# A change to a kernel

A Trainium2 kernel in raw Bass. Each change is traced through the code before it is run; then its result is given, and at the end why.

## The inputs

From the reference program:

~~~python
D_MODEL = 1024
BATCH = 1
SEQ = 1024
DEPTH = 2
N_MEM = 256
HEAD_DIM = 64
FOX_HEADS = 8
RET_HEADS = 4
MEM_HEADS = 4
FOX_W = FOX_HEADS * HEAD_DIM
RET_W = RET_HEADS * HEAD_DIM
MEM_W = MEM_HEADS * HEAD_DIM
D_MIX = FOX_W + RET_W + MEM_W
Q_BLOCK = 128
RET_CHUNK = 128
ROPE_BASE = 10000.0
EPS = 1e-6
SPLIT_SIZES = [FOX_W, FOX_W, FOX_W, FOX_W, FOX_HEADS, RET_W, RET_W, RET_W, RET_W, MEM_W, MEM_W]
D_IN = sum(SPLIT_SIZES)
SPLIT_OFFSETS = [int(o) for o in np.cumsum(SPLIT_SIZES)[:-1]]
kernel_name = "hybrid_fox_retnet_memxattn_trunk"
_drawn_inputs = setup_inputs
def setup_inputs(seed: int = 0) -> dict:
    key = jax.random.key(seed)
    ks = jax.random.split(key, 10)
    f32 = jnp.float32
    x = jax.random.normal(ks[0], (BATCH, SEQ, D_MODEL), f32)
    mem = jax.random.normal(ks[1], (BATCH, N_MEM, D_MODEL), f32)
    w_in = jax.random.normal(ks[2], (DEPTH, D_MODEL, D_IN), f32) * D_MODEL ** -0.5
    b_f = jnp.linspace(1.0, 5.0, FOX_HEADS, dtype=f32)[None, :] + 0.1 * jax.random.normal(ks[3], (DEPTH, FOX_HEADS), f32)
    w_out = jax.random.normal(ks[4], (DEPTH, D_MIX, D_MODEL), f32) * D_MIX ** -0.5
    w_mem_kv = jax.random.normal(ks[5], (DEPTH, D_MODEL, 2 * MEM_W), f32) * D_MODEL ** -0.5
    pre_norm = 1.0 + 0.02 * jax.random.normal(ks[6], (DEPTH, D_MODEL), f32)
    post_norm = 1.0 + 0.02 * jax.random.normal(ks[7], (DEPTH, D_MODEL), f32)
    mem_norm = 1.0 + 0.02 * jax.random.normal(ks[8], (DEPTH, D_MODEL), f32)
    return {"x": x, "mem": mem, "w_in": w_in, "b_f": b_f, "w_out": w_out,
            "w_mem_kv": w_mem_kv, "pre_norm": pre_norm, "post_norm": post_norm,
            "mem_norm": mem_norm}
def setup_inputs(seed=0):
    import zlib
    import numpy as np
    out = dict(_drawn_inputs(seed))
    spreads = {}
    factors = {'mem_norm': 8.0}
    for name, (base, spread) in spreads.items():
        noise = np.random.default_rng([zlib.crc32(name.encode()), seed]).standard_normal(out[name].shape)
        drawn = base * np.exp(spread * noise) if base else spread * noise
        out[name] = __import__('jax').numpy.asarray(drawn.astype(out[name].dtype))
    for name, factor in factors.items():
        out[name] = (out[name] * factor).astype(out[name].dtype)
    return out
~~~

## The kernel

This version passes the check below. Parts that the changes do not touch are left out, as marked.

~~~python
from contextlib import ExitStack
import concourse.bass as bass
from concourse import mybir
F32 = mybir.dt.float32
F16 = mybir.dt.float16
BF16 = mybir.dt.bfloat16
I32 = mybir.dt.int32
ALU = mybir.AluOpType
ACT = mybir.ActivationFunctionType
AX = mybir.AxisListType
RMAX = bass.bass_isa.ReduceOp.max
P = 128
D = 1024
S = 1024
DEPTH = 2
HD = 64
N_MEM = 256
FOX, RET, MEM = 8, 4, 4
EPS = 1e-6
ND = D // P
NT = S // P
NMT = N_MEM // P
HALF = S // 512
FOX_W, RET_W, MEM_W = FOX * HD, RET * HD, MEM * HD
C_FF = 4 * FOX_W
C_RQ = C_FF + FOX
C_RK = C_RQ + RET_W
# ... lines 28 to 40 stand in the diff
for _n, _c in _USES:
    PJ[_n] = N_PJ
# ... lines 43 to 60 stand in the diff
CR = 2
def n_full(u):
# ... lines 63 to 69 stand in the diff
N_SPLIT = len(SPLIT)
NAT = [(PJ["mk"] + i, 8) for i in range(2)] + [(PJ["mq"] + i, 4) for i in range(4)] + \
      [(PJ["fq"] + i, 4) for i in range(8)] + [(PJ["fk"] + i, 8) for i in range(8)]
NAT_AT = {u: v for v, (u, _) in enumerate(NAT)}
NAT_LAYER = 16 * sum(n for v, (_, n) in enumerate(NAT) if v % 2 == 0)
assert NAT_LAYER == 16 * sum(n for v, (_, n) in enumerate(NAT) if v % 2 == 1)
# ... lines 76 to 81 stand in the diff
    ctx = ExitStack()
    with ctx:
        def sb(name, shape, dt=F32):
            return ctx.enter_context(nc.sbuf_tensor(name, shape, dt))
        def sem(name):
            return ctx.enter_context(nc.semaphore(name))
        hT = sb("hT", [P, 2, ND, S], F16)
# ... lines 89 to 91 left out
        cb = sb("cb", [P, 2, S])
        tp = sb("tp", [P, 3, S])
        pt = sb("pt", [P, 2, 2, S], F16)
# ... lines 95 to 110 left out
        rstd = sb("rstd", [P, N_SS])
        negh = sb("negh", [P, 4])
        ones1 = sb("ones1", [P, 1])
# ... lines 114 to 124 stand in the diff
        fo = sb("fo", [P, 2, NT])
        zeta_c, xi_c, dc_c = tab[:, 0:4], tab[:, 4:8], tab[:, 8:12]
        ident = tab[:, 12:140]
        ident_b, mask_b = msk[:, 0, :], msk[:, 1, :]
        def words(a, n, rows=P):
            return region[0:rows, a:a + n]
        xin = words(0, 8192).rearrange("p (t n) -> p t n", t=NT)
        memin = words(14336, 2048).rearrange("p (t n) -> p t n", t=NMT)
        rtab = words(0, 1024)
        cos_t, sin_t, decay_t = rtab[:, 0:256], rtab[:, 256:512], rtab[:, 512:1024]
        memT = words(12288, 2048).bitcast(F16).rearrange("p (a t n) -> p a t n", a=2, t=ND)
# ... lines 136 to 149 left out
        mqst = words(13056, 2048).bitcast(F16).rearrange("p (h n) -> p h n", h=MEM)
        mkst = words(15104, 1024).bitcast(F16).rearrange("p (h a n) -> p h a n", h=MEM, a=2)
        mvs = words(9728, 512).bitcast(F16).rearrange("p (a t n) -> p a t n", a=2, t=NMT)
        qst = words(0, 4096).bitcast(F16).rearrange("p (h n) -> p h n", h=FOX)
        kst = words(4096, 8192).bitcast(F16).rearrange("p (h a n) -> p h a n", h=FOX, a=2)
# ... lines 155 to 161 stand in the diff
        ret_a, ret_o, ret_kv = sp[:, 0, 0:512], sp[:, 0, 512:1024], sp[0:HD, 1, 0:256]
        def tr_bank(u):
            if TR_ATT <= u < TR_Y:
# ... lines 165 to 168 left out
        held = sem("held")
# ... lines 170 to 173 left out
        x_in = [sem(f"x_in{s}") for s in range(NT)]
        mem_in = sem("mem_in")
        rtab_in = sem("rtab_in")
# ... lines 177 to 182 stand in the diff
        gabs_ok = sem("gabs_ok")
        amax_p = sem("amax_p")
        amax_a = sem("amax_a")
# ... lines 186 to 189 left out
        rstd_ok = sem("rstd_ok")
        xh_ok = sem("xh_ok")
        pj_full = sem("pj_full")
        pj_hi = sem("pj_hi")
        pj_free = sem("pj_free")
        silu_ok = sem("silu_ok")
        tr_full = sem("tr_full")
        tr_hi = sem("tr_hi")
        tr_free = sem("tr_free")
# ... lines 199 to 213 left out
        s_free = sem("s_free")
        nm_ok = sem("nm_ok")
        p_ok = sem("p_ok")
        pv_done = sem("pv_done")
        ys_ok = sem("ys_ok")
        o_ok = sem("o_ok")
        out_ok = sem("out_ok")
        def chunk_src(l, c):
            width, c0, _ = CHUNKS[c]
            w = w_mkv if c == MKV else (w_out if c >= WO0 else w_in)
            return w.rearrange("l (p t) n -> l p t n", p=P)[l, :, :, c0:c0 + width]
        x_rows = x.rearrange("b (t p) d -> (b t) p d", p=P)
        mem_rows = mem.rearrange("b (t p) d -> (b t) p d", p=P)
# ... lines 227 to 235 stand in the diff
            def load_w(l, c):
                q.wait_ge(w_ok, l * NCH + c + 1)
                q.sem_inc(held, 1)
                q.dma_start(stage[:, :, 0:CHUNKS[c][0]], chunk_src(l, c)).then_inc(w_in_sb, 16)
            def spread(l, u, dst, k_like, head0, s0, n):
                slot = NAT_AT[u] % 2
                q.wait_ge(pj_free, l * N_PJ + u + 1 + CR)
                for b in range(2):
# ... lines 244 to 246 left out
                    if k_like:
                        for a, part in ((0, hi), (1, lo)):
                            for r in range(2):
                                q.dma_start(dst[HD * r:HD * r + HD, h, a, s0:s0 + n], part).then_inc(stk_in[slot], 16)
                    else:
                        q.dma_start(dst[0:HD, h, s0:s0 + n], hi).then_inc(stk_in[slot], 16)
                        q.dma_start(dst[HD:P, h, s0:s0 + n], lo).then_inc(stk_in[slot], 16)
            for s in range(NT):
# ... lines 255 to 276 stand in the diff
                load_w(l, FQ)
                load_w(l, FK)
                for i in range(8):
# ... lines 280 to 284 left out
                for h in range(2):
                    q.dma_start(cb[:, h, :], cdram[h].partition_broadcast(P)).then_inc(cb_in[h], 16)
                for i in range(8):
                    spread(l, PJ["fk"] + i, kst, True, 2 * (i // 2), 512 * (i % 2), 512)
# ... lines 289 to 311 stand in the diff
            pool.memset(negh[:], -0.5)
            pool.memset(msk[:], 0.0)
            pool.drain()
# ... lines 315 to 318 left out
            pool.drain()
            pool.memset(ones1[:], 1.0)
            pool.memset(gcol[:, G_ONE, :], 1.0).then_inc(consts, 1)
            def chunk_max(l, c):
                pool.wait_ge(amax_p, l * NCH + c + 1)
                pool.sem_inc(held, 1)
                pool.partition_all_reduce(amax[:], pmax[:], P, RMAX).then_inc(amax_a, 1)
            def inv_rms(l, j):
                pool.wait_ge(ss_ok, l * N_SS + j + 1)
                pool.sem_inc(held, 1)
                pool.tensor_scalar(msq[:, j:j + 1], ssq[:, j:j + 1], 1.0 / D, EPS, ALU.mult, ALU.add)
                pool.drain()
                pool.tensor_tensor(rstd[:, j:j + 1], msq[:, j:j + 1], negh[:, 0:1], ALU.pow).then_inc(rstd_ok, 1)
            pool.wait_ge(consts, 1)
            with pool.Fori(0, DEPTH) as l:
# ... lines 334 to 341 stand in the diff
                    pool.wait_ge(gss_ok, l * NT + s + 1)
                    pool.sem_inc(held, 1)
# ... lines 344 to 350 stand in the diff
        @block.scalar
        def _(act):
            def prep(l, c, k):
                if not 3 <= k <= 6:
                    return
                width, slot = CHUNKS[c][0], c % 2
                if k == 3:
                    act.wait_ge(w_scale, l * NCH + c + 1)
                    if c >= 2:
                        act.wait_ge(pj_full, l * N_FULL + n_full(LAST[c - 2] + 1))
                for dt in (2 * (k - 3), 2 * (k - 3) + 1):
                    last = act.activation(wp[:, slot, 0, dt, 0:width], stage[:, dt, 0:width], ACT.Copy,
                                          scale=gs[:, slot, dt:dt + 1])
                last.then_inc(w_hi, 1)
            def split_hi(l, u, dst, n):
                act.wait_ge(pj_full, l * N_FULL + n_full(u) + 1)
                if u in NAT_AT and NAT_AT[u] >= 2:
                    prev = NAT[NAT_AT[u] - 2][0]
                    act.wait_ge(stk_in[NAT_AT[u] % 2], l * NAT_LAYER + nat_count(prev))
                act.activation(dst, pj[:, u % 2, 0:n], ACT.Copy).then_inc(pj_hi, 1)
            def tr_split_hi(l, u, dst, shape_t):
                act.wait_ge(tr_full, l * N_TR + u + 1)
                n = shape_t * P
                src = tr_bank(u)[:, 0:n]
# ... lines 375 to 430 stand in the diff
                    prep(l, RZ, k)
                act.wait_ge(fa_ok, l + 1)
                act.activation(fabs[:], fabs[:], ACT.Exp, scale=-1.0).then_inc(fe_ok, 1)
                act.wait_ge(fe_ok, l + 1)
# ... lines 435 to 450 stand in the diff
                    prep(l, FK, i)
                for i in range(8):
                    u = PJ["fk"] + i
# ... lines 454 to 468 left out
                for s in range(NT):
                    j = NMT + NT + s
                    act.wait_ge(o_ok, l * NT + s + 1)
# ... lines 472 to 477 stand in the diff
                after_o = u - 1 in range(PJ["mo"], PJ["mo"] + MEM) or u - 1 in range(PJ["fo"], PJ["fo"] + FOX)
                pe.wait_ge(pj_free, l * N_PJ + u + (2 if after_o else 1))
            def rows_unit(l, u, c, lhs, t, c0, n, tiles=(0, ND)):
                if tiles[0] == 0:
                    open_unit(l, u)
                for dt in range(*tiles):
                    for a, b in ((0, 0), (0, 1), (1, 0)):
                        last = pe.matmul(pj[:, u % 2, 0:n], lhs[:, a, dt, t * P:t * P + P],
                                         wp[:, c % 2, b, dt, c0:c0 + n],
                                         start=(dt == 0 and a + b == 0), stop=(dt == ND - 1 and a == 1))
                if tiles[1] == ND:
                    last.then_inc(pj_full, 1)
            def cols_unit(l, u, c, rhs, e0, s0, n):
                open_unit(l, u)
                for dt in range(ND):
                    for a, b in ((0, 0), (0, 1), (1, 0)):
                        last = pe.matmul(pj[:, u % 2, 0:n], wp[:, c % 2, a, dt, e0:e0 + P],
                                         rhs[:, b, dt, s0:s0 + n],
                                         start=(dt == 0 and a + b == 0), stop=(dt == ND - 1 and a == 1))
                last.then_inc(pj_full, 1)
            def chunk_ready(l, c):
                pe.wait_ge(w_ok, l * NCH + c + 2)
            def transposes(l, u, srcs, rows=P):
                pe.wait_ge(tr_free, l * N_TR + u + (0 if TR_ATT <= u < TR_Y else 1))
                if rows != P:
                    pe.sem_inc(held, 1)
                for k, src in enumerate(srcs):
                    last = pe.transpose(tr_bank(u)[0:rows, k * P:k * P + P], src, ident)
                last.then_inc(tr_full, 1)
            def ret_out(l, s):
# ... lines 508 to 512 left out
                for h in range(RET):
                    e = slice(h * HD, h * HD + HD)
                    last = pe.matmul(ret_o[:, e], aT[:, r, h * P:h * P + P], rv[:, r, e], start=True, stop=True)
                if s > 0:
                    for h in range(RET):
                        e = slice(h * HD, h * HD + HD)
                        last = pe.matmul(ret_o[:, 256 + h * HD:256 + h * HD + HD], qkT[:, r, 0, h * P:h * P + P],
                                         state[:, r, e], start=True, stop=True)
                last.then_inc(ro_full, 1)
# ... lines 522 to 525 left out
            def ret_scores(l, s):
                r = s % 2
                pe.wait_ge(tr_free, l * N_TR + TR_RET + 2 * s + 2 + CR)
                for h in range(RET):
                    last = pe.matmul(ret_a[:, h * P:h * P + P], qkT[:, r, 1, h * P:h * P + P],
                                     qkT[:, r, 0, h * P:h * P + P], start=True, stop=True)
                last.then_inc(ra_full, 1)
                if s > 0:
                    pe.wait_ge(state_ok, l * NT + s)
                for h in range(RET):
                    e = slice(h * HD, h * HD + HD)
# ... lines 537 to 573 stand in the diff
                pe.wait_ge(pj_free, l * N_PJ + PJ["fo" if ITEMS[i0][0] else "mo"] + CR)
                pe.wait_ge(tr_free, l * N_TR + ITEM_TR[i0][0] + CR)
                item_scores(l, i0)
                item_scores(l, i0 + 1)
                for i in range(i0, end + 2):
# ... lines 579 to 582 left out
                    if i < end:
                        item_transposes(l, i)
# ... lines 585 to 601 stand in the diff
                chunk_ready(l, RKRV)
                for s in range(NT + 2):
# ... lines 604 to 614 left out
                for b in range(2):
                    transposes(l, TR_F + b, [fcol[:, s, :] for s in range(4 * b, 4 * b + 4)], FOX)
# ... lines 617 to 631 stand in the diff
                chunk_ready(l, FK)
                for i in range(8):
                    cols_unit(l, PJ["fk"] + i, FK, hT, (i // 2) * P, 512 * (i % 2), 512)
# ... lines 635 to 657 left out
        def _(dve):
# ... lines 659 to 693 left out
            def split_lo(l, u, hi, lo, n):
                dve.wait_ge(pj_hi, l * N_SPLIT + SPLIT.index(u) + 1)
                dve.tensor_tensor(lo, pj[:, u % 2, 0:n], hi, ALU.subtract).then_inc(pj_free, 1)
            def tr_split_lo(l, u, hi, lo, w):
                dve.wait_ge(tr_hi, l * N_HI + n_hi(u) + 1)
                src = tr_bank(u)[:, 0:w * P]
                if len(hi.shape) == 3:
                    src = src.rearrange("p (t n) -> p t n", t=w)
                dve.tensor_tensor(lo, src, hi, ALU.subtract).then_inc(tr_free, 1)
            def gate(l, u, z, s, c0, width):
                dve.wait_ge(silu_ok, l * N_Z + z + 1)
                yv = y[:, s, c0:c0 + width]
                dve.tensor_tensor(yv, yv, tp[:, u % 2, 0:width], ALU.mult).then_inc(pj_free, 1)
            def rotary(src, dst, scale):
# ... lines 708 to 710 left out
                last = dve.scalar_tensor_tensor(rot[:, 1, :].rearrange("p (h j) -> p h j", j=32), s8, scale, sin_now,
                                                ALU.mult, ALU.mult)
                return last
            def rotary_sum(dst):
# ... lines 715 to 718 left out
                return dve.tensor_tensor(d[:, :, 1, :], t1[:, :, 1, :], t2[:, :, 0, :], ALU.add)
            def heads(ap):
                return ap.rearrange("p (h e) -> p h e", h=RET)
# ... lines 722 to 769 stand in the diff
                dve.tensor_scalar(sc2[:, kind, 0:1], unsc[:, cq:cq + 1], unsc[:, ck:ck + 1], HD ** -0.5,
                                  ALU.mult, ALU.mult)
                dve.tensor_scalar(sc2[:, kind, 2:3], sval[:, cq:cq + 1], sval[:, ck:ck + 1], -(HD ** 0.5),
                                  ALU.mult, ALU.mult)
                dve.drain()
                dve.tensor_scalar(sc2[:, kind, 1:2], sc2[:, kind, 0:1], -1.0, None, ALU.mult)
                dve.drain()
            dve.wait_ge(consts, 1)
            dve.sem_inc(pj_free, CR)
# ... lines 779 to 809 stand in the diff
                    u = PJ["ffrq"] + s
                    dve.drain()
# ... lines 812 to 816 left out
                    rotary(pj[:, u % 2, FOX:FOX + RET_W], None, unsc[:, FFRQ:FFRQ + 1]).then_inc(pj_free, 1)
                    dve.drain()
                    rotary_sum(qr[:, s, :])
                    prep(l, RKRV, s)
                dve.drain()
                dve.scalar_tensor_tensor(fabs[:], fcol[:], -1.0, fcol[:], ALU.mult, ALU.max).then_inc(fa_ok, 1)
                dve.tensor_scalar(sc2[:, 0, 0:1], unsc[:, RKRV:RKRV + 1], HD ** -0.5, None, ALU.mult)
                dve.drain()
                for s in range(NT + 3):
# ... lines 826 to 866 left out
                    if 1 <= s <= NT:
# ... lines 868 to 874 left out
                        else:
                            dve.tensor_tensor(heads(rst), heads(state[:, r, :]), over_head(dc_c[0:HD, :], HD),
                                              ALU.mult)
                            dve.drain()
                            dve.tensor_tensor(state[:, 1 - r, :], rst, ret_kv, ALU.add).then_inc(state_ok, 1)
# ... lines 880 to 883 left out
                for b in range(2):
                    u = TR_F + b
                    dve.wait_ge(tr_full, l * N_TR + u + 1)
                    dve.tensor_tensor_scan(crow[:, 512 * b:512 * b + 512],
# ... lines 888 to 908 stand in the diff
                    prep(l, FK, i)
                attention_scale(1, FQ, FK)
                dve.tensor_scalar(crow, crow, sc2[0:FOX, 1, 2:3], None, ALU.mult).then_inc(crow_ok, 1)
                for i in range(8):
                    sl = NAT_AT[PJ["fk"] + i] % 2
# ... lines 914 to 919 left out
                for s in range(NT + 1):
                    if s < NT:
                        gate(l, PJ["fz"] + s, 2 * NT + s, s, 0, FOX_W)
                        dve.drain()
# ... lines 924 to 982 left out
def kernel(**inputs):
# ... lines 984 to 990 left out
    for name, a in feed:
        arrays[f"in_{name}"] = a
        args.append(nc.dram_tensor(f"in_{name}", a.shape, _mybir.dt.from_np(a.dtype), kind="ExternalInput").ap())
    args.append(nc.dram_tensor("out_0", (1, S, D), _mybir.dt.float32, kind="ExternalOutput").ap())
# ... lines 995 to 997 left out
~~~

## The check

Each version is built for the chip and then run in the instruction-level simulator with its race detector on. The run must end, and the outputs must be finite and agree with the reference within bounds. A version can fail by a data race, a semaphore race, a deadlock, NaN or inf, wrong values, a read of memory that it has not written, or a refusal by the build. The simulator fills memory that was never written with NaN and refuses most reads of bytes that still belong to an earlier tile.

## Change 1, to the kernel above

~~~diff
--- before.py
+++ after.py
@@ -28,13 +28,13 @@
 C_RZ = C_RK + 2 * RET_W
 C_MQ = C_RZ + RET_W
 C_MZ = C_MQ + MEM_W
-MKV, FFRQ, RKRV, RZ, MQ, MZ, FQ, FK, FV, FZ, WO0, WO1 = range(12)
+FFRQ, RKRV, RZ, MKV, MQ, MZ, FQ, FK, FV, FZ, WO0, WO1 = range(12)
 G_PRE, G_MEM, G_ONE = range(3)
-CHUNKS = [(2 * MEM_W, 0, G_MEM), (FOX + RET_W, C_FF, G_PRE), (2 * RET_W, C_RK, G_PRE), (RET_W, C_RZ, G_PRE),
+CHUNKS = [(FOX + RET_W, C_FF, G_PRE), (2 * RET_W, C_RK, G_PRE), (RET_W, C_RZ, G_PRE), (2 * MEM_W, 0, G_MEM),
           (MEM_W, C_MQ, G_PRE), (MEM_W, C_MZ, G_PRE), (FOX_W, 0, G_PRE), (FOX_W, FOX_W, G_PRE),
           (FOX_W, 2 * FOX_W, G_PRE), (FOX_W, 3 * FOX_W, G_PRE), (512, 0, G_ONE), (512, 512, G_ONE)]
 NCH = len(CHUNKS)
-_USES = [("mk", 2), ("mv", NMT), ("ffrq", NT), ("rkrv", NT), ("rz", NT), ("mq", 4), ("mo", MEM), ("mz", NT),
+_USES = [("ffrq", NT), ("rkrv", NT), ("rz", NT), ("mk", 2), ("mv", NMT), ("mq", 4), ("mz", NT), ("mo", MEM),
          ("fq", 8), ("fk", 8), ("fv", NT), ("fo", FOX), ("fz", NT), ("wo0", NT), ("wo1", NT)]
 PJ = {}
 N_PJ = 0
@@ -43,18 +43,21 @@
     N_PJ += _c
 assert N_PJ % 2 == 0
 TR_NORM = 0
-TR_RET = TR_NORM + 2 * (NMT + NT)
+TR_RET = TR_NORM + 2 * NT
 TR_F = TR_RET + 2 * NT
-TR_ATT = TR_F + 2
-ITEMS = [(0, h, t, NMT) for h in range(MEM) for t in range(NT)] + \
-        [(1, h, t, t + 1) for h in range(FOX) for t in range(NT)]
-N_MI = MEM * NT
+TR_MEM = TR_F + 2
+TR_ATT = TR_MEM + 2 * NMT
+GRP = 4
+ITEMS = [(0, h, t, GRP, NMT) for h in range(MEM) for t in range(0, NT, GRP)] + \
+        [(1, h, t, 1, t + 1) for h in range(FOX) for t in range(NT)]
+N_MI = MEM * NT // GRP
+N_FI = FOX * NT
 N_IT = len(ITEMS)
 ITEM_TR = []
 _u = TR_ATT
 for _it in ITEMS:
-    ITEM_TR.append(list(range(_u, _u + (_it[3] + 3) // 4)))
-    _u += (_it[3] + 3) // 4
+    ITEM_TR.append(list(range(_u, _u + (_it[3] * _it[4] + 3) // 4)))
+    _u += (_it[3] * _it[4] + 3) // 4
 TR_Y = _u
 N_TR = TR_Y + 2 * NT
 assert N_TR % 2 == 0 and N_IT % 2 == 0
@@ -63,7 +66,7 @@
     return u - min(max(u - PJ["mo"], 0), MEM) - min(max(u - PJ["fo"], 0), FOX)
 N_FULL = n_full(N_PJ)
 def n_hi(u):
-    return u - min(max(u - TR_RET, 0), TR_ATT - TR_RET)
+    return u - min(max(u - TR_RET, 0), TR_MEM - TR_RET)
 N_HI = n_hi(N_TR)
 SPLIT = [PJ["mk"], PJ["mk"] + 1] + [PJ["mv"] + i for i in range(NMT)] + [PJ["mq"] + i for i in range(4)] + \
         [PJ["fq"] + i for i in range(8)] + [PJ["fk"] + i for i in range(8)] + [PJ["fv"] + i for i in range(NT)]
@@ -76,6 +79,7 @@
 def nat_count(u):
     v = NAT_AT[u]
     return 16 * sum(n for w, (_, n) in enumerate(NAT) if w <= v and w % 2 == v % 2)
+OUT_LAYER = 16 * (NT // 2)
 N_Z = 3 * NT
 N_SS = NMT + 2 * NT
 def build(nc, x, mem, w_in, b_f, w_out, w_mkv, g_pre, g_post, g_mem, tables, out):
@@ -114,11 +118,13 @@
         gss = sb("gss", [P, NT, 4])
         gms = sb("gms", [P, NT, 4])
         gnr = sb("gnr", [P, NT, 4])
+        mxm = sb("mxm", [P, 4, GRP])
+        nmm = sb("nmm", [P, 4, GRP])
         sc2 = sb("sc2", [P, 2, 3])
         mx = sb("mx", [P, 4])
         nm = sb("nm", [P, 4])
-        rs = sb("rs", [P, 2, NT])
-        rec = sb("rec", [P, 2, NT])
+        rs = sb("rs", [P, 4, NT])
+        rec = sb("rec", [P, 4, NT])
         ymax = sb("ymax", [P, NT])
         ysc = sb("ysc", [P, NT])
         yun = sb("yun", [P, NT])
@@ -155,7 +161,6 @@
         fvs = words(12288, 4096).bitcast(F16).rearrange("p (a t n) -> p a t n", a=2, t=NT)
         ost = xin
         gpost = cb[:, 0, :]
-        mzero = cb[:, 0, 0:N_MEM]
         pj = ctx.enter_context(nc.psum_tensor("pj", [P, 2, 512], F32))
         tr = ctx.enter_context(nc.psum_tensor("tr", [P, 2, 512], F32))
         sp = ctx.enter_context(nc.psum_tensor("sp", [P, 2, S], F32))
@@ -177,6 +182,7 @@
         xr_in = [sem("xr_in0"), sem("xr_in1")]
         st_out = [sem("st_out0"), sem("st_out1")]
         stk_in = [sem("stk_in0"), sem("stk_in1")]
+        res_in = [sem("res_in0"), sem("res_in1")]
         c_out = sem("c_out")
         cb_in = [sem("cb_in0"), sem("cb_in1")]
         consts = sem("consts")
@@ -227,9 +233,6 @@
         out_rows = out.rearrange("b (t p) d -> (b t) p d", p=P)
         def norm_rows(j):
             return xin[:, j, :] if j < NT else memin[:, j - NT, :]
-        def norm_dst(j):
-            t = j if j < NT else j - NT
-            return (hT if j < NT else memT), slice(t * P, t * P + P)
         block = ctx.enter_context(nc.Block())
         @block.sync
         def _(q):
@@ -255,22 +258,22 @@
                 q.dma_start(xin[:, s, :], x_rows[s]).then_inc(x_in[s], 16)
                 if s == 1:
                     q.dma_start(tab[:], tables[:, 0:140]).then_inc(tab_in, 16)
-            q.dma_start(out_rows[0:NT // 2], x_rows[0:NT // 2]).then_inc(st_out[0], 16)
-            q.dma_start(out_rows[NT // 2:NT], x_rows[NT // 2:NT]).then_inc(st_out[1], 16)
+            q.dma_start(out_rows[0:NT // 2], x_rows[0:NT // 2]).then_inc(res_in[0], 16)
+            q.dma_start(out_rows[NT // 2:NT], x_rows[NT // 2:NT]).then_inc(res_in[1], 16)
             with q.Fori(0, DEPTH) as l:
-                q.dma_start(memin, mem.rearrange("b (t p) d -> p (b t) d", p=P)).then_inc(mem_in, 16)
-                load_w(l, MKV)
+                load_w(l, FFRQ)
                 for g, src in ((G_PRE, g_pre), (G_MEM, g_mem)):
                     q.dma_start(gcol[:, g, :], src.rearrange("l (p t) -> l p t", p=P)[l]).then_inc(g_in, 16)
                 q.dma_start(bfb[:], b_f[l].partition_broadcast(P)).then_inc(g_in, 16)
-                load_w(l, FFRQ)
-                q.wait_ge(tr_free, l * N_TR + 2 * NT + CR)
+                q.dma_start(memin, mem.rearrange("b (t p) d -> p (b t) d", p=P)).then_inc(mem_in, 16)
+                q.wait_ge(tr_free, l * N_TR + 2 + CR)
                 q.dma_start(rtab, tables[:, 140:1164]).then_inc(rtab_in, 16)
+                load_w(l, RKRV)
+                load_w(l, RZ)
+                load_w(l, MKV)
+                load_w(l, MQ)
                 for i in range(2):
                     spread(l, PJ["mk"] + i, mkst, True, 2 * i, 0, N_MEM)
-                load_w(l, RKRV)
-                load_w(l, RZ)
-                load_w(l, MQ)
                 load_w(l, MZ)
                 for i in range(4):
                     spread(l, PJ["mq"] + i, mqst, False, 2 * (i // 2), 512 * (i % 2), 512)
@@ -289,23 +292,21 @@
                 load_w(l, FZ)
                 load_w(l, WO0)
                 for h in range(2, FOX):
-                    q.wait_ge(s_free, l * N_IT + N_MI + NT * (h - 1) + CR)
+                    q.wait_ge(s_free, l * N_FI + NT * (h - 1) + CR)
                     q.dma_start(cb[:, h % 2, :], cdram[h].partition_broadcast(P)).then_inc(cb_in[h % 2], 16)
-                q.wait_ge(s_free, l * N_IT + N_IT + CR)
+                q.wait_ge(s_free, l * N_FI + N_FI + CR)
                 q.dma_start(gpost, g_post[l].partition_broadcast(P)).then_inc(gp_in, 16)
                 load_w(l, WO1)
                 q.wait_ge(pj_free, l * N_PJ + PJ["wo0"] + CR)
+                q.sem_inc(held, 1)
                 for i in range(2):
-                    q.wait_ge(st_out[i], l * 16 * (NT // 2) + 16)
+                    q.wait_ge(res_in[i], 16)
+                    q.wait_ge(st_out[i], l * OUT_LAYER + OUT_LAYER)
+                    q.sem_inc(held, 1)
                 for s in range(2):
                     q.dma_start(tp[:, s, :], out_rows[s]).then_inc(xr_in[s], 16)
-                for s in range(NT):
-                    q.wait_ge(out_ok, l * NT + s + 1 + CR)
-                    q.dma_start(out_rows[s], xin[:, s, :]).then_inc(st_out[s % 2], 16)
-                    if s + 2 < NT:
-                        q.dma_start(tp[:, s % 2, :], out_rows[s + 2]).then_inc(xr_in[s % 2], 16)
             for i in range(2):
-                q.wait_ge(st_out[i], 16 + DEPTH * 16 * (NT // 2))
+                q.wait_ge(st_out[i], OUT_LAYER + DEPTH * OUT_LAYER)
             q.wait_ge(c_out, 16 * DEPTH)
         @block.gpsimd
         def _(pool):
@@ -334,8 +335,7 @@
                 for j in range(NMT + NT):
                     inv_rms(l, j)
                     if j == 3:
-                        chunk_max(l, MKV)
-                chunk_max(l, FFRQ)
+                        chunk_max(l, FFRQ)
                 chunk_max(l, RKRV)
                 chunk_max(l, RZ)
                 for s in range(NT):
@@ -344,7 +344,7 @@
                     pool.tensor_scalar(gms[:, s, :], gss[:, s, :], 1.0 / HD, EPS, ALU.mult, ALU.add)
                     pool.drain()
                     pool.tensor_tensor(gnr[:, s, :], gms[:, s, :], negh[:], ALU.pow).then_inc(gnr_ok, 1)
-                for c in range(MQ, NCH):
+                for c in range(MKV, NCH):
                     chunk_max(l, c)
                 for j in range(NMT + NT, N_SS):
                     inv_rms(l, j)
@@ -375,56 +375,54 @@
                 if len(dst.shape) == 3:
                     src = src.rearrange("p (t n) -> p t n", t=shape_t)
                 act.activation(dst, src, ACT.Copy).then_inc(tr_hi, 1)
-            def silu(l, u, c, width):
+            def silu(l, u, c, width, dst=None):
                 act.wait_ge(pj_full, l * N_FULL + n_full(u) + 1)
-                act.activation(tp[:, u % 2, 0:width], pj[:, u % 2, 0:width], ACT.Silu,
+                act.activation(tp[:, u % 2, 0:width] if dst is None else dst, pj[:, u % 2, 0:width], ACT.Silu,
                                scale=unsc[:, c:c + 1]).then_inc(silu_ok, 1)
             def attend(l, i0, n_items):
                 for i in range(i0, i0 + n_items + 1):
                     if i < i0 + n_items:
-                        kind, h, t, nk = ITEMS[i]
+                        kind, h, t, nt, nk = ITEMS[i]
                         act.wait_ge(nm_ok, l * N_IT + i + 1)
-                        act.activation(tp[:, i % 3, 0:nk * P], tp[:, i % 3, 0:nk * P], ACT.Exp,
-                                       bias=nm[:, i % 4:i % 4 + 1], scale=sc2[:, kind, 0:1],
-                                       accum_out=rs[:, h % 2, t:t + 1]).then_inc(p_ok, 1)
+                        n = nk * P
+                        for j in range(nt):
+                            src = tp[:, i % 3, 0:n] if kind else sp[:, i % 2, j * n:j * n + n]
+                            bias = nm[:, i % 4:i % 4 + 1] if kind else nmm[:, i % 4, j:j + 1]
+                            last = act.activation(tp[:, i % 3, j * n:j * n + n], src, ACT.Exp, bias=bias,
+                                                  scale=sc2[:, kind, 0:1], accum_out=rs[:, h % 4, t + j:t + j + 1])
+                        last.then_inc(p_ok, 1)
                     if i > i0:
                         j = i - 1
-                        nk = ITEMS[j][3]
+                        nb = ITEMS[j][3] * ITEMS[j][4]
                         if j - 2 >= i0:
                             act.wait_ge(pv_done, l * N_IT + j - 1)
                         for b, u in enumerate(ITEM_TR[j]):
-                            w = min(4, nk - 4 * b)
+                            w = min(4, nb - 4 * b)
                             tr_split_hi(l, u, pt[:, j % 2, 0, 512 * b:512 * b + w * P], w)
             act.wait_ge(tab_in, 16)
             with act.Fori(0, DEPTH) as l:
                 def squares(j):
                     if j < NT:
                         act.wait_ge(x_in[j], 16)
-                        if j == 0:
-                            act.wait_ge(out_ok, l * NT + CR)
+                        act.wait_ge(out_ok, l * NT + j + 1)
                     elif j == NT:
                         act.wait_ge(mem_in, l * 16 + 16)
                     if j >= 1:
                         act.wait_ge(ss_ok, l * N_SS + j)
                     act.activation(junk, norm_rows(j), ACT.Square, accum_out=ssq[:, j:j + 1]).then_inc(ss_ok, 1)
+                def store(l, s):
+                    act.wait_ge(out_ok, l * NT + s + 1 + NT)
+                    act.dma_start(out_rows[s], xin[:, s, :]).then_inc(st_out[s % 2], 16)
+                    if s + 2 < NT:
+                        act.dma_start(tp[:, s % 2, :], out_rows[s + 2]).then_inc(xr_in[s % 2], 16)
                 squares(0)
                 squares(1)
-                for j in range(NT + NMT):
-                    if j + 2 < NT + NMT:
-                        squares(j + 2)
-                    dst, cs = norm_dst(j)
+                for j in range(NT):
+                    squares(j + 2)
                     for b in range(2):
-                        tr_split_hi(l, TR_NORM + 2 * j + b, dst[:, 0, 4 * b:4 * b + 4, cs], 4)
+                        tr_split_hi(l, TR_NORM + 2 * j + b, hT[:, 0, 4 * b:4 * b + 4, j * P:j * P + P], 4)
                     if j >= 1:
-                        prep(l, MKV, j - 1)
-                for i in range(4):
-                    u = i
-                    if i < 2:
-                        split_hi(l, u, pt[:, NAT_AT[u] % 2, 0, 0:N_MEM], N_MEM)
-                    else:
-                        split_hi(l, u, mvs[:, 0, i - 2, :], MEM_W)
-                    prep(l, FFRQ, 2 * i)
-                    prep(l, FFRQ, 2 * i + 1)
+                        prep(l, FFRQ, j - 1)
                 for k in range(NT):
                     prep(l, RKRV, k)
                 for k in range(NT):
@@ -435,16 +433,28 @@
                 act.activation(fabs[:], fabs[:], ACT.Ln, bias=1.0).then_inc(fl_ok, 1)
                 for s in range(NT):
                     silu(l, PJ["rz"] + s, RZ, RET_W)
-                    prep(l, MQ, s)
+                    prep(l, MKV, s)
+                    if 2 <= s < 2 + NMT:
+                        for b in range(2):
+                            tr_split_hi(l, TR_MEM + 2 * (s - 2) + b,
+                                        memT[:, 0, 4 * b:4 * b + 4, (s - 2) * P:(s - 1) * P], 4)
+                for i in range(2 + NMT):
+                    u = PJ["mk"] + i
+                    if i < 2:
+                        split_hi(l, u, pt[:, NAT_AT[u] % 2, 0, 0:N_MEM], N_MEM)
+                    else:
+                        split_hi(l, u, mvs[:, 0, i - 2, :], MEM_W)
+                    prep(l, MQ, 2 * i)
+                    prep(l, MQ, 2 * i + 1)
                 for i in range(4):
                     u = PJ["mq"] + i
                     split_hi(l, u, pt[:, NAT_AT[u] % 2, 0, 0:512], 512)
                     prep(l, MZ, 2 * i)
                     prep(l, MZ, 2 * i + 1)
+                for s in range(NT):
+                    silu(l, PJ["mz"] + s, MZ, MEM_W, y[:, s, FOX_W + RET_W:D])
+                    prep(l, FQ, s)
                 attend(l, 0, N_MI)
-                for s in range(NT):
-                    silu(l, PJ["mz"] + s, MZ, MEM_W)
-                    prep(l, FQ, s)
                 for i in range(8):
                     u = PJ["fq"] + i
                     split_hi(l, u, pt[:, NAT_AT[u] % 2, 0, 0:512], 512)
@@ -472,6 +482,9 @@
                     act.wait_ge(ss_ok, l * N_SS + j)
                     act.activation(words(8192, 1024), ost[:, s, :], ACT.Square,
                                    accum_out=ssq[:, j:j + 1]).then_inc(ss_ok, 1)
+                    if s >= 1:
+                        store(l, s - 1)
+                store(l, NT - 1)
         @block.tensor
         def _(pe):
             def open_unit(l, u):
@@ -537,37 +550,44 @@
                     last = pe.matmul(ret_kv[:, e], kz[:, r, e], rv[:, r, e], start=True, stop=True)
                 last.then_inc(rkv_full, 1)
             def item_scores(l, i):
-                kind, h, t, nk = ITEMS[i]
-                pe.wait_ge(s_free, l * N_IT + i + 1)
-                q = (qst if kind else mqst)[:, h, t * P:t * P + P]
+                kind, h, t, nt, nk = ITEMS[i]
+                if kind:
+                    pe.wait_ge(s_free, l * N_FI + i - N_MI + 1)
+                elif i >= 2:
+                    pe.wait_ge(p_ok, l * N_IT + i - 1)
                 k = kst if kind else mkst
-                for a in range(0, nk * P, 512):
-                    n = min(512, nk * P - a)
-                    o = sp[:, i % 2, a:a + n]
-                    diag = kind and a + n == nk * P
-                    pe.matmul(o, q, k[:, h, 0, a:a + n], start=True, stop=False)
-                    last = pe.matmul(o, q, k[:, h, 1, a:a + n], start=False, stop=not diag)
-                    if diag:
-                        last = pe.matmul(sp[:, i % 2, a + n - P:a + n], ident_b, mask_b, start=False, stop=True)
+                for j in range(nt):
+                    q = (qst if kind else mqst)[:, h, (t + j) * P:(t + j + 1) * P]
+                    for a in range(0, nk * P, 512):
+                        n = min(512, nk * P - a)
+                        c0 = j * nk * P + a
+                        o = sp[:, i % 2, c0:c0 + n]
+                        diag = kind and a + n == nk * P
+                        pe.matmul(o, q, k[:, h, 0, a:a + n], start=True, stop=False)
+                        last = pe.matmul(o, q, k[:, h, 1, a:a + n], start=False, stop=not diag)
+                        if diag:
+                            last = pe.matmul(sp[:, i % 2, a + n - P:a + n], ident_b, mask_b, start=False, stop=True)
                 last.then_inc(s_full, 1)
             def item_transposes(l, i):
                 pe.wait_ge(p_ok, l * N_IT + i + 1)
-                nk = ITEMS[i][3]
+                nb = ITEMS[i][3] * ITEMS[i][4]
                 for b, u in enumerate(ITEM_TR[i]):
-                    transposes(l, u, [tp[:, i % 3, k * P:k * P + P] for k in range(4 * b, min(nk, 4 * b + 4))])
+                    transposes(l, u, [tp[:, i % 3, k * P:k * P + P] for k in range(4 * b, min(nb, 4 * b + 4))])
             def item_values(l, i):
-                kind, h, t, nk = ITEMS[i]
+                kind, h, t, nt, nk = ITEMS[i]
                 u = (PJ["fo"] if kind else PJ["mo"]) + h
                 if t == 0:
                     open_unit(l, u)
                 pe.wait_ge(tr_free, l * N_TR + ITEM_TR[i][-1] + 1 + CR)
                 v = fvs if kind else mvs
-                o = pj[:, 0, t * HD:t * HD + HD]
                 e = slice(h * HD, h * HD + HD)
-                for k in range(nk):
-                    for a, b in ((0, 0), (0, 1), (1, 0)):
-                        last = pe.matmul(o, pt[:, i % 2, a, k * P:k * P + P], v[:, b, k, e],
-                                         start=(k == 0 and a + b == 0), stop=(k == nk - 1 and a == 1))
+                for j in range(nt):
+                    o = pj[:, 0, (t + j) * HD:(t + j + 1) * HD]
+                    for k in range(nk):
+                        p0 = (j * nk + k) * P
+                        for a, b in ((0, 0), (0, 1), (1, 0)):
+                            last = pe.matmul(o, pt[:, i % 2, a, p0:p0 + P], v[:, b, k, e],
+                                             start=(k == 0 and a + b == 0), stop=(k == nk - 1 and a == 1))
                 last.then_inc(pv_done, 1)
             def attend(l, i0, n_items):
                 end = i0 + n_items
@@ -585,17 +605,13 @@
             pe.wait_ge(consts, 1)
             pe.wait_ge(tab_in, 16)
             with pe.Fori(0, DEPTH) as l:
-                for j in range(NMT + NT):
+                def norm_transposes(j, u):
                     pe.wait_ge(xh_ok, l * (NMT + NT) + j + 1)
                     for b in range(2):
-                        transposes(l, TR_NORM + 2 * j + b,
-                                   [norm_rows(j)[:, k:D:ND] for k in range(4 * b, 4 * b + 4)])
+                        transposes(l, u + b, [norm_rows(j)[:, k:D:ND] for k in range(4 * b, 4 * b + 4)])
+                for j in range(NT):
+                    norm_transposes(j, TR_NORM + 2 * j)
                 pe.wait_ge(tr_free, l * N_TR + TR_RET + CR)
-                chunk_ready(l, MKV)
-                for i in range(2):
-                    cols_unit(l, PJ["mk"] + i, MKV, memT, i * P, 0, N_MEM)
-                for i in range(NMT):
-                    rows_unit(l, PJ["mv"] + i, MKV, memT, i, MEM_W, MEM_W)
                 chunk_ready(l, FFRQ)
                 for s in range(NT):
                     rows_unit(l, PJ["ffrq"] + s, FFRQ, hT, s, 0, FOX + RET_W)
@@ -617,15 +633,23 @@
                 chunk_ready(l, RZ)
                 for s in range(NT):
                     rows_unit(l, PJ["rz"] + s, RZ, hT, s, 0, RET_W)
+                    if 2 <= s < 2 + NMT:
+                        norm_transposes(NT + s - 2, TR_MEM + 2 * (s - 2))
+                pe.wait_ge(tr_free, l * N_TR + TR_ATT + CR)
+                chunk_ready(l, MKV)
+                for i in range(2):
+                    cols_unit(l, PJ["mk"] + i, MKV, memT, i * P, 0, N_MEM)
+                for i in range(NMT):
+                    rows_unit(l, PJ["mv"] + i, MKV, memT, i, MEM_W, MEM_W)
                 chunk_ready(l, MQ)
                 for i in range(4):
                     cols_unit(l, PJ["mq"] + i, MQ, hT, (i // 2) * P, 512 * (i % 2), 512)
+                chunk_ready(l, MZ)
+                for s in range(NT):
+                    rows_unit(l, PJ["mz"] + s, MZ, hT, s, 0, MEM_W)
                 for b in range(2):
                     pe.wait_ge(stk_in[b], l * NAT_LAYER + nat_count(PJ["mq"] + 2 + (b - NAT_AT[PJ["mq"] + 2]) % 2))
                 attend(l, 0, N_MI)
-                chunk_ready(l, MZ)
-                for s in range(NT):
-                    rows_unit(l, PJ["mz"] + s, MZ, hT, s, 0, MEM_W)
                 chunk_ready(l, FQ)
                 for i in range(8):
                     cols_unit(l, PJ["fq"] + i, FQ, hT, (i // 2) * P, 512 * (i % 2), 512)
@@ -722,48 +746,59 @@
             def over_head(col, n=P):
                 return col.unsqueeze(2).to_broadcast([n, RET, HD])
             def item_max(l, i, i0):
-                kind, h, t, nk = ITEMS[i]
+                kind, h, t, nt, nk = ITEMS[i]
                 n = nk * P
                 dve.wait_ge(s_full, l * N_IT + i + 1)
+                if not kind:
+                    dve.tensor_reduce(mxm[:, i % 4, :], sp[:, i % 2, :].rearrange("p (t n) -> p t n", t=nt), AX.X,
+                                      ALU.max)
+                    dve.drain()
+                    dve.tensor_scalar(nmm[:, i % 4, :], mxm[:, i % 4, :], sc2[:, kind, 1:2], None,
+                                      ALU.mult).then_inc(nm_ok, 1)
+                    return
                 if i - 3 >= i0:
                     dve.wait_ge(tr_full, l * N_TR + ITEM_TR[i - 3][-1] + 1)
-                if kind and t == 0:
+                if t == 0:
                     dve.wait_ge(cb_in[h % 2], l * 16 * (FOX // 2) + 16 * (h // 2) + 16)
                 dve.sem_inc(held, 1)
-                bias = cb[:, h % 2, 0:n] if kind else mzero
-                dve.tensor_tensor_reduce(tp[:, i % 3, 0:n], sp[:, i % 2, 0:n], bias, 1.0, -3.0e38, ALU.add, ALU.max,
+                dve.tensor_tensor_reduce(tp[:, i % 3, 0:n], sp[:, i % 2, 0:n], cb[:, h % 2, 0:n], 1.0, -3.0e38, ALU.add, ALU.max,
                                          mx[:, i % 4:i % 4 + 1]).then_inc(s_free, 1)
                 dve.drain()
                 dve.tensor_scalar(nm[:, i % 4:i % 4 + 1], mx[:, i % 4:i % 4 + 1], sc2[:, kind, 1:2], None,
                                   ALU.mult).then_inc(nm_ok, 1)
             def head_out(l, i):
-                kind, h, t, nk = ITEMS[i]
+                kind, h = ITEMS[i][0:2]
                 u = (PJ["fo"] if kind else PJ["mo"]) + h
                 c = FV if kind else MKV
                 c0 = (0 if kind else FOX_W + RET_W) + h * HD
-                r = h % 2
+                r = h % 4
                 dve.wait_ge(pv_done, l * N_IT + i + 1)
                 dve.reciprocal(rec[:, r, :], rs[:, r, :])
                 dve.drain()
                 dve.tensor_scalar(rec[:, r, :], rec[:, r, :], unsc[:, c:c + 1], None, ALU.mult)
                 dve.drain()
-                dve.tensor_tensor(y[:, :, c0:c0 + HD], pj[:, 0, :].rearrange("p (t e) -> p t e", t=NT),
-                                  rec[:, r, :].unsqueeze(2).to_broadcast([P, NT, HD]), ALU.mult).then_inc(pj_free, 1)
+                yv = y[:, :, c0:c0 + HD]
+                o = pj[:, 0, :].rearrange("p (t e) -> p t e", t=NT)
+                over_row = rec[:, r, :].unsqueeze(2).to_broadcast([P, NT, HD])
+                if not kind:
+                    dve.tensor_tensor(yv, yv, over_row, ALU.mult)
+                    dve.drain()
+                dve.tensor_tensor(yv, o, over_row if kind else yv, ALU.mult).then_inc(pj_free, 1)
             def attend(l, i0, n_items):
                 end = i0 + n_items
                 item_max(l, i0, i0)
                 item_max(l, i0 + 1, i0)
                 for i in range(i0, end + 2):
+                    j = i - 1
+                    if i0 <= j < end:
+                        nb = ITEMS[j][3] * ITEMS[j][4]
+                        for b, u in enumerate(ITEM_TR[j]):
+                            w = min(4, nb - 4 * b)
+                            sl = slice(512 * b, 512 * b + w * P)
+                            tr_split_lo(l, u, pt[:, j % 2, 0, sl], pt[:, j % 2, 1, sl], w)
                     if i + 2 < end:
                         item_max(l, i + 2, i0)
-                    j = i - 1
-                    if i0 <= j < end:
-                        nk = ITEMS[j][3]
-                        for b, u in enumerate(ITEM_TR[j]):
-                            w = min(4, nk - 4 * b)
-                            sl = slice(512 * b, 512 * b + w * P)
-                            tr_split_lo(l, u, pt[:, j % 2, 0, sl], pt[:, j % 2, 1, sl], w)
-                    if i0 <= i - 2 and ITEMS[i - 2][2] == NT - 1:
+                    if i0 <= i - 2 and ITEMS[i - 2][2] + ITEMS[i - 2][3] == NT:
                         head_out(l, i - 2)
                 dve.drain()
             def attention_scale(kind, cq, ck):
@@ -779,31 +814,28 @@
             dve.sem_inc(tr_free, CR)
             dve.sem_inc(s_free, CR)
             dve.sem_inc(w_ok, 1)
-            dve.sem_inc(out_ok, CR)
+            dve.sem_inc(out_ok, NT)
+            for i in range(2):
+                dve.sem_inc(st_out[i], OUT_LAYER)
             dve.wait_ge(tab_in, 16)
             with dve.Fori(0, DEPTH) as l:
                 dve.wait_ge(g_in, l * 48 + 48)
                 dve.scalar_tensor_tensor(gabs[:], gcol[:], -1.0, gcol[:], ALU.mult, ALU.max).then_inc(gabs_ok, 1)
-                for j in range(-1, NT + NMT):
-                    if j + 1 < NT + NMT:
-                        dve.wait_ge(rstd_ok, l * N_SS + j + 2)
-                        dve.tensor_scalar(norm_rows(j + 1), norm_rows(j + 1), rstd[:, j + 1:j + 2], None,
-                                          ALU.mult).then_inc(xh_ok, 1)
-                    if j >= 0:
-                        dst, cs = norm_dst(j)
-                        for b in range(2):
-                            tr_split_lo(l, TR_NORM + 2 * j + b, dst[:, 0, 4 * b:4 * b + 4, cs],
-                                        dst[:, 1, 4 * b:4 * b + 4, cs], 4)
+                def norm(j):
+                    dve.wait_ge(rstd_ok, l * N_SS + j + 1)
+                    if j < NT:
+                        dve.wait_ge(st_out[j % 2], l * OUT_LAYER + 16 * (j // 2) + 16)
+                    dve.tensor_scalar(norm_rows(j), norm_rows(j), rstd[:, j:j + 1], None, ALU.mult).then_inc(xh_ok, 1)
+                norm(0)
+                for j in range(NT):
+                    if j + 1 < NT:
+                        norm(j + 1)
+                    for b in range(2):
+                        cs = slice(j * P, j * P + P)
+                        tr_split_lo(l, TR_NORM + 2 * j + b, hT[:, 0, 4 * b:4 * b + 4, cs],
+                                    hT[:, 1, 4 * b:4 * b + 4, cs], 4)
                     if j >= 1:
-                        prep(l, MKV, j - 1)
-                for i in range(4):
-                    if i < 2:
-                        sl = NAT_AT[i] % 2
-                        split_lo(l, i, pt[:, sl, 0, 0:N_MEM], pt[:, sl, 1, 0:N_MEM], N_MEM)
-                    else:
-                        split_lo(l, i, mvs[:, 0, i - 2, :], mvs[:, 1, i - 2, :], MEM_W)
-                    prep(l, FFRQ, 2 * i)
-                    prep(l, FFRQ, 2 * i + 1)
+                        prep(l, FFRQ, j - 1)
                 dve.wait_ge(rtab_in, l * 16 + 16)
                 dve.sem_inc(held, 1)
                 for s in range(NT):
@@ -888,21 +920,36 @@
                                            ones1[0:FOX, :].to_broadcast([FOX, 512]), tr[0:FOX, u % 2, :],
                                            crow[:, 511:512] if b else 0.0, ALU.mult, ALU.add).then_inc(tr_free, 1)
                     dve.drain()
+                norm(NT)
+                norm(NT + 1)
                 for s in range(NT):
                     gate(l, PJ["rz"] + s, s, s, FOX_W, RET_W)
-                    prep(l, MQ, s)
+                    prep(l, MKV, s)
+                    if 2 <= s < 2 + NMT:
+                        cs = slice((s - 2) * P, (s - 1) * P)
+                        for b in range(2):
+                            tr_split_lo(l, TR_MEM + 2 * (s - 2) + b, memT[:, 0, 4 * b:4 * b + 4, cs],
+                                        memT[:, 1, 4 * b:4 * b + 4, cs], 4)
+                for i in range(2 + NMT):
+                    u = PJ["mk"] + i
+                    if i < 2:
+                        sl = NAT_AT[u] % 2
+                        split_lo(l, u, pt[:, sl, 0, 0:N_MEM], pt[:, sl, 1, 0:N_MEM], N_MEM)
+                    else:
+                        split_lo(l, u, mvs[:, 0, i - 2, :], mvs[:, 1, i - 2, :], MEM_W)
+                    prep(l, MQ, 2 * i)
+                    prep(l, MQ, 2 * i + 1)
                 for i in range(4):
                     sl = NAT_AT[PJ["mq"] + i] % 2
                     split_lo(l, PJ["mq"] + i, pt[:, sl, 0, 0:512], pt[:, sl, 1, 0:512], 512)
                     prep(l, MZ, 2 * i)
                     prep(l, MZ, 2 * i + 1)
                 attention_scale(0, MQ, MKV)
-                dve.memset(mzero, 0.0)
-                dve.drain()
+                for s in range(NT):
+                    dve.wait_ge(silu_ok, l * N_Z + NT + s + 1)
+                    dve.sem_inc(pj_free, 1)
+                    prep(l, FQ, s)
                 attend(l, 0, N_MI)
-                for s in range(NT):
-                    gate(l, PJ["mz"] + s, NT + s, s, FOX_W + RET_W, MEM_W)
-                    prep(l, FQ, s)
                 for i in range(8):
                     sl = NAT_AT[PJ["fq"] + i] % 2
                     split_lo(l, PJ["fq"] + i, pt[:, sl, 0, 0:512], pt[:, sl, 1, 0:512], 512)
~~~

### Trace

1. The diff, hunk by hunk.
- Constants: chunk order FFRQ, RKRV, RZ, MKV, MQ, MZ. PJ order has mk/mv after rz, and mz before mo. TR_MEM is new. Memory items carry four row tiles.
- `n_hi` skips units TR_RET..TR_MEM. `OUT_LAYER` = 64.
- `mxm`, `nmm` are new, `rs`/`rec` have 4 slots, `mzero` is gone, `res_in` is new.
- sync: loads reordered. Residual copies signal `res_in`. The output stores leave this queue.
- gpsimd: `chunk_max` order.
- scalar: memory Exp reads `sp`, mz Silu writes `y`, new `store`, `squares` waits on `out_ok`.
- tensor: memory transposes inside rz, grouped scores and values.
- vector: grouped max, `head_out`, `norm` with a `st_out` wait, preloads of `out_ok` and `st_out`.

2. Counts. PJ: ffrq 0, rkrv 8, rz 16, mk 24, mv 26, mq 28, mz 32, mo 40, fq 44, fk 52, fv 60, fo 68, fz 76, wo0 84, wo1 92, N_PJ 100. TR: TR_RET 16, TR_F 32, TR_MEM 34, TR_ATT 38. Memory items 8 x 2 = 16 units give 54, fox 96 gives TR_Y 150, N_TR 166. N_IT = 8 + 64 = 72. Both asserts hold. `n_hi(34)` = 34 - 16 - 2 = 16, which matches 16 hi splits so far.

3. Do grouped items fit? 4 x 2 x 128 = 1024 columns: `sp[:, i%2]` is 1024 fp32 in two banks, and each 256-column score stays in one bank. `tp` and `pt` slots are 1024 wide. PV outputs `(t+j)*64` end at 512. All fit.

4. Can scores overwrite `sp` while Exp reads it? Item i >= 2 waits `p_ok >= l*N_IT + i - 1`, that is, item i-2 finished Exp, and Exp had waited for `nm_ok`, so the maximum was read too. Items 0 and 1 follow `pj_free >= PJ["mo"] + CR`, which comes after the retention work on the vector queue. Ordered.

5. Can Exp of item 3 overwrite `tp[:,0]` before item 0 is transposed? The removed vector wait on `tr_full` has a replacement: at trip i=2 the scalar queue runs `tr_split_hi` for item 1, which waits for item 1's `tr_full`, later than item 0's. At i=7 the previous trip splits item 5, covering item 4. The overwrite is ordered. `pt` keeps its `pv_done` wait.

6. mz path: Silu writes `y[:, s, 768:1024]`. The vector queue waits for `silu_ok`, then does `sem_inc(pj_free, 1)`. Could that increment overtake mq's last `split_lo`? `attention_scale` ends in `dve.drain()`, so mq is complete. `head_out` then multiplies `y` by `rec`, drains, and multiplies by `pj`. Its SBUF/PSUM operands are legal.

7. Region. `rtab` (words 0..1024) covers `xin` row 0; the wait `tr_free >= 2 + CR` means both transposes of row 0 are evacuated. `memT` 12288..14336 against `mqst` 13056..15104: the spread waits for mq to be freed, after mk/mv on the tensor queue. `mkst` against `memin`: mk comes after the tensor engine's TR_ATT wait. Now `memin` also lives through retention; those region aliases are left out, so this stays unknown.

8. `prep(l, FFRQ, j - 1)` runs k = 0..6. The scalar half needs only 3..6: complete. The vector half formerly got 0..8 for its first chunk, and every other chunk gets 0..7; its body is left out. If it acts at k=7 the tensor engine would hang on `chunk_ready`. Open, not provable from the printed lines.

9. The mk spread sits after `load_w(l, MQ)`, which needs MKV prepared (rz loop). `load_w(l, MZ)` needs MQ prepared (mk/mv loop), which needs no spread. mq0 needs mk0's `stk_in`, whose spread needs only mk freed. No cycle among these.

10. `st_out`. The vector engine preloads 64 on each. `store(l, s)` does `act.dma_start(out_rows[s], xin[:, s, :]).then_inc(st_out[s % 2], 16)`. Layer 0 puts rows 0, 2, 4, 6 on `st_out[0]`. Does anything order store 2 after completion of store 0? Store 2 waits for `out_ok` of row 2, which comes from the vector engine's output and depends on `xr_in` for the load into `tp`, a different transfer. No printed line between them waits for `st_out`. So all four can be in flight.

11. Who waits? In layer 1 `norm(0)` waits `st_out[0] >= 64 + 0 + 16` = 80, then overwrites `xin[:, 0, :]`. `norm(2)` waits 96, `norm(4)` 112, `norm(6)` 128. The total is 128, so only the last is a full count. At 80, store 0 may have given 10 and store 2 another 6. The Trainium skill's DMA page says two in-flight DMAs sharing one semaphore can satisfy such a wait early, and that completion is not FIFO per issuing engine. Different increments can meet 80.

12. Is some earlier wait a full one? The sync wait `st_out >= l*OUT_LAYER + OUT_LAYER` needs 128 only in layer 1, before the output phase, after `norm`. `squares(j)` waits for `out_ok`, the producer of the row and not its store. `rstd_ok` follows only `ss_ok`. The end of the vector layer body is left out; the printed lines hold no full wait. In the removed code `st_out` was waited at totals only.

13. Residual path: `res_in` takes one DMA each and is waited at 16. Layer 1 loads `out_rows` after the full 128. For rows 2 and up, `xr_in` is reused only after the earlier row is consumed. This path closes.

14. Weighing: the partial `st_out` waits in layer 1 are a semaphore race over concurrent stores, with an overwrite of `xin` behind them. The possible missing k=7 step would hang layer 0 but rests on unseen code, and so does the region overlap. The forecast is a semaphore race on `st_out`.

Verdict before the run: it fails with a semaphore race (chance of passing: 35 in 100).

### Result

The version passed the check.

## Why change 1 passed

A near version failed with a data race:

~~~text
RaceCondition: Single-core race (core 0)
READ(rs) without proper synchronization with prior op WRITE(rs) which is Activation instruction #135, but this READ is only synchronized with Activation instructions through #134.
Prior Instruction I-1150 : ACT Activation wait:S[nm_ok]>=R[Activation_tmp_1147] out=[dt.float32@tp_set+1024:[[3072, 128], [1, 256]], dt.float32@rs_set:[[16, 128], [1, 1]]] in=[dt.float32@sp_set:[[2048, 128], [1, 256]], dt.float32@nmm_set:[[16, 128], [1, 1]], dt.float32@sc2_set:[[6, 128], [1, 1]], 0] func=ActivationFunctionType.Exp 
[cut]
~~~

From that version to this one:

~~~diff
--- before.py
+++ after.py
@@ -124,6 +124,6 @@
         mx = sb("mx", [P, 4])
         nm = sb("nm", [P, 4])
-        rs = sb("rs", [P, 2, NT])
-        rec = sb("rec", [P, 2, NT])
+        rs = sb("rs", [P, 4, NT])
+        rec = sb("rec", [P, 4, NT])
         ymax = sb("ymax", [P, NT])
         ysc = sb("ysc", [P, NT])
@@ -390,5 +390,5 @@
                             bias = nm[:, i % 4:i % 4 + 1] if kind else nmm[:, i % 4, j:j + 1]
                             last = act.activation(tp[:, i % 3, j * n:j * n + n], src, ACT.Exp, bias=bias,
-                                                  scale=sc2[:, kind, 0:1], accum_out=rs[:, h % 2, t + j:t + j + 1])
+                                                  scale=sc2[:, kind, 0:1], accum_out=rs[:, h % 4, t + j:t + j + 1])
                         last.then_inc(p_ok, 1)
                     if i > i0:
@@ -772,5 +772,5 @@
                 c = FV if kind else MKV
                 c0 = (0 if kind else FOX_W + RET_W) + h * HD
-                r = h % 2
+                r = h % 4
                 dve.wait_ge(pv_done, l * N_IT + i + 1)
                 dve.reciprocal(rec[:, r, :], rs[:, r, :])
~~~

The tightest place is the reuse of `rs`. Memory heads now take two items each. The vector queue's trip 2 runs `item_max` for item 4, whose `nm_ok` releases Exp of item 4 (head 2, t = 0). `head_out` for head 0 (item 1) runs only in trip 3, and nothing makes that Exp wait for it.

With `rs[:, h % 2, ...]`, head 2 writes slot 0, which head 0 has yet to read. The message fits item 4: `nmm_set` and `rs_set` at offset 0, `sp_set` at offset 0, and `tp_set+1024` as elements, slot 1 = 4 % 3. The READ is likely the `reciprocal` of head 0, since the message does not print it.

With `h % 4`, the four memory heads never share a slot. Fox head 0 reuses slot 0 at item 8, in the second `attend` call, long after `head_out` in trip 3. Among fox heads a slot returns after 32 items. In the kernel before the change a memory head had eight items, so two slots were enough: head 2 began at item 16, and head 0 was read in trip 9.

The rule comes from the code and the message: a slot may be rewritten only when its last reader precedes the signal that releases the writer.

On a chip. No chip run of this version is shown, and a pass in the simulator leaves that open.

The trace in hindsight. No step visited `accum_out=rs[:, h % 4, t + j:t + j + 1]`; step 1 listed four slots and step 3 did not ask why. Following item 4's `nm_ok` against `head_out(l, i - 2)` would have shown it.

Step 10 went wrong: it dismissed `xr_in` as "a different transfer". `store` issues the load of row s+2 right after store s on the same queue. Row s+2 must consume that load before `out_ok` releases store s+2; the consumer is not printed. The DMA page says a semaphore increment lands only after every earlier write of its SDMA engine. Both transfers span 128 partitions, so all 16 engines. A full `xr_in` count therefore implies that store s has landed with its increments. Step 11's mix of 10 and 6 cannot arise, and 80, 96 and 112 are sound waits. Whether the simulator accepts them by this rule is not shown.

Step 8's possible k = 7 hang did not occur in the run.

To carry over. When work items are grouped so that a head has fewer of them, recount how many items ahead the writer may run and compare that with every per-head slot count. Before calling a shared DMA semaphore racy, check whether a fully awaited later DMA on the same queue and the same engines separates the increments.
